# A change to a kernel

A Trainium2 kernel in raw Bass. Each change is traced through the code before it is run; then its result is given, and at the end why.

## The inputs

From the reference program:

~~~python
D_MODEL = 1024
BATCH = 1
SEQ = 256
DEPTH = 2
DEC_BATCH = 8
DEC_SEQ = 1
PAST_LEN = 2048
PAGE_SIZE = 128
N_A_LAYERS = DEPTH // 2
N_B_LAYERS = DEPTH - N_A_LAYERS
ML_HEADS = 4
ML_DK = 128
ML_DV = 256
ML_CHUNK = 128
ML_IN_W = 2 * ML_HEADS * ML_DK + 2 * ML_HEADS * ML_DV + 2 * ML_HEADS
ML_FORGET_BIAS = 3.0
M_INIT = -1e30
MLA_HEADS = 8
NOPE_DIM = 128
ROPE_DIM = 64
V_DIM = 128
Q_LORA = 384
KV_LORA = 256
ROPE_THETA = 10000.0
Q_BLOCK = 128
N_EXPERTS = 64
TOP_K = 8
N_GROUPS = 8
TOPK_GROUPS = 4
EXPERT_FF = 256
SHARED_FF = 256
ROUTED_SCALE = 2.5
EXPERT_BLOCK = 128
NORM_EPS = 1e-6
kernel_name = 'yoco_mlstm_mla_moe_adaln_step'
~~~

The reference program's inputs, by name, type and shape:

~~~text
x_prompt: float32 [1, 256, 1024]
x_sample: float32 [8, 1, 1024]
state_mlstm_C: float32 [1, 8, 4, 128, 256]
state_mlstm_n: float32 [1, 8, 4, 128]
state_mlstm_m: float32 [1, 8, 4]
cache_latent: float32 [160, 128, 256]
cache_krope: float32 [160, 128, 64]
page_table: int32 [8, 16]
c_prompt: float32 [1, 1024]
c_sample: float32 [8, 1024]
w_ada: float32 [2, 1024, 6144]
b_ada: float32 [2, 6144]
g_mix: float32 [2, 1024]
g_ffn: float32 [2, 1024]
w_mlstm_in: float32 [1, 1024, 3080]
b_mlstm_gates: float32 [1, 8]
g_mlstm_head: float32 [1, 1024]
w_mlstm_out: float32 [1, 1024, 1024]
w_ada_kv: float32 [1024, 2048]
b_ada_kv: float32 [2048]
g_kv_in: float32 [1024]
w_dkv: float32 [1024, 320]
g_kv_lat: float32 [256]
w_uk: float32 [256, 8, 128]
w_uv: float32 [256, 8, 128]
w_dq: float32 [1, 1024, 384]
g_q_lat: float32 [1, 384]
w_uq: float32 [1, 384, 1536]
w_mla_out: float32 [1, 1024, 1024]
w_router: float32 [2, 1024, 64]
b_router: float32 [2, 64]
w_exp_gate: float32 [2, 64, 1024, 256]
w_exp_up: float32 [2, 64, 1024, 256]
w_exp_down: float32 [2, 64, 256, 1024]
w_sh_gate: float32 [2, 1024, 256]
w_sh_up: float32 [2, 1024, 256]
w_sh_down: float32 [2, 256, 1024]
g_final: float32 [1024]
~~~

## The kernel

This version passes the check below. Parts that the changes do not touch are left out, as marked.

~~~python
from contextlib import ExitStack
import numpy as np
import concourse.bass as bass
from concourse import mybir
ALU = mybir.AluOpType
ACT = mybir.ActivationFunctionType
F32 = mybir.dt.float32
I32 = mybir.dt.int32
AX_X = mybir.AxisListType.X
P = 128
D = 1024
KC = D // P
TP = 256
TS = 8
T = TP + TS
TPAD = 3 * P
H = 4
DK, DV = 128, 256
L = 128
VA = DV + 1
AH = 8
NOPE, ROPE, VD = 128, 64, 128
QL, CL = 384, 256
PAGES, PAGE = 16, 128
E = 64
FF = 256
# ... lines 27 to 44 left out
YPAD = 8
NOROW = 1 << 20
LCAP = 5 * SLOTS
C_ID, C_STRIU, C_TRIU, C_CAUS, C_ONES = 0, 128, 256, 384, 512
# ... lines 49 to 58 left out
C_FOLD = C_HEAD + 8
C_ROW0 = C_FOLD + E
# ... lines 61 to 68 left out
def constants():
# ... lines 70 to 79 left out
    half = ROPE // 2
# ... lines 81 to 111 left out
    def step(self, ins):
        self.n += 1
        ins.then_inc(self.sem, 1)
        self.eng.wait_ge(self.sem, self.base + self.n)
# ... lines 116 to 118 left out
def rep(ap, axis, n):
    a = ap.unsqueeze(axis)
    shape = list(a.shape)
    shape[axis] = n
    return a.to_broadcast(shape)
def decoder_step(nc, a, outs):
    (y_p, y_s, o_pC, o_pn, o_pm, o_plat, o_pkr, o_sC, o_sn, o_sm, o_slat, o_skr) = outs
    ctx = ExitStack()
    with ctx:
        def sb(name, shape, dt=F32):
            return ctx.enter_context(nc.sbuf_tensor(name, shape, dt))
        NORM = {tag: n + 1 for n, tag in enumerate(("mix0", "ffn0", "mix1", "lat", "ql", "ffn1", "fin"))}
        NORM_SQ = {tag: n + 1 for n, tag in enumerate(("mix0", "lat"))}
        SQ_FROM = {"ffn0": 0, "mix1": 8, "ffn1": 25, "fin": 33}
# ... lines 133 to 145 stand in the diff
        HEAD_S = {tag: n + 1 for n, tag in enumerate(("w0", "w1", "o0", "w2", "o1", "w3", "o2", "o3"))}
        ROUTE_V = {tag: n + 1 for n, tag in enumerate(("lg_out", "mask"))}
        ROUTE_A = {tag: n + 1 for n, tag in enumerate(("sig_exp", "maskT"))}
        ROUTE = {tag: n + 1 for n, tag in enumerate(("logits", "sel_ps", "maskT_ps", "rank_ps"))}
# ... lines 150 to 155 stand in the diff
        def ev(name):
            if name not in sems:
                sems[name] = ctx.enter_context(nc.semaphore("s_" + name))
# ... lines 159 to 164 stand in the diff
        xT = sb("xT", [P, KC, T])
        hT = sb("hT", [P, KC, TPAD])
        xn = sb("xn", [P, KC, T])
# ... lines 168 to 175 left out
        small = sb("small", [P, 512])
# ... lines 177 to 181 left out
        arena = sb("arena", [P, 26880])
        ident = cst[:, C_ID:C_ID + P]
        ones = cst[:, C_ONES:C_ONES + P]
# ... lines 185 to 189 left out
            def take(*shape, parts=P, dt=F32):
                n = int(np.prod(shape))
                v = arena[0:parts, at[0]:at[0] + n]
                at[0] += n
                assert at[0] <= 26880, at[0]
                if dt is not F32:
                    v = v.bitcast(dt)
                if len(shape) > 1:
                    names = "abcd"[:len(shape)]
                    v = v.rearrange(f"p ({' '.join(names)}) -> p {' '.join(names)}",
                                    **{k: s for k, s in zip(names, shape)})
                return v
            return take
        take = carve()
        x_rows = take(3, D)
        c_rows = take(D)
        c_exp = take(72)
        rowA = take(P)
        rowB = take(P)
        take = carve()
# ... lines 210 to 221 left out
        rowsS = take(16, 8, parts=H)
        row_wi = take(L + 24, parts=H)
# ... lines 224 to 232 left out
        s_rows = take(3 * P + 2)
# ... lines 234 to 242 left out
        wi_diag = h_flat[0:H, 768:768 + 100].rearrange("p (h x) -> p h x", h=H)
# ... lines 244 to 280 left out
        take = carve()
# ... lines 282 to 286 left out
        rt = take(9, 3, E)
# ... lines 288 to 292 left out
        w8 = take(3, 8)
# ... lines 294 to 297 left out
        over = take(18, parts=E)
# ... lines 299 to 302 left out
        w_rows = take(TS, 8, parts=TS)
        w64 = take(TS, parts=E)
        row_f = take(E // 2)
        row_i = take(E // 2, dt=I32)
        tok_of = take(NPAIR, dt=I32)
# ... lines 308 to 326 stand in the diff
        latc = [take(PAGES, CL) for _ in range(2)]
        krc = [take(PAGES, ROPE) for _ in range(2)]
        third = ring[:, 0:3, :].rearrange("p s n -> p (s n)")
# ... lines 330 to 404 left out
        def _(sp):
            sp.dma_start(cst[:, 0:C_SEL], a["consts"][:, 0:C_SEL]).then_inc(ev("in_ident"), 16)
            for t in range(2):
                sp.dma_start(x_rows[:, t, :], a["x_prompt"][0, t * P:(t + 1) * P, :]).then_inc(ev("in_x"), 16)
            sp.dma_start(x_rows[0:TS, 2, :], a["x_sample"].rearrange("b s d -> (b s) d")).then_inc(ev("in_x"), 16)
            sp.dma_start(cst[:, C_SEL:], a["consts"][:, C_SEL:]).then_inc(ev("in_cst"), 16)
            for q, (src, k, cols) in enumerate(straight_a):
                if q >= RING:
                    sp.wait_ge(ev("usedA"), q - RING + 1)
                s = (A_SLOT + q) % RING
                dst = slot(s, k, cols) if k > 1 else ring[:, s, :]
                sp.dma_start(dst, src).then_inc(ev(f"loaded{s}"), 16)
            def experts(l, first):
# ... lines 418 to 422 left out
                def gate_up(j, es, wait):
                    for u in range(2):
                        v = pair_slots(l, j, u)
                        for x, w in enumerate((gate, up)):
                            wait("gu", j, u, x)
                            sp.dma_start(v[:, x, :], one(w, es[u])
                                         ).then_inc(ev(f"gu_in{l}_{j}"), 16)
                def downs(j, es, wait, us=(0, 1)):
                    for u in us:
                        wait("dn", j, u, 2)
                        sp.dma_start(pair_slots(l, j, u)[:, 2, :], one(down, es[u])
                                     ).then_inc(ev(f"dn_in{l}_{j}"), 16)
                def steady(step):
                    def wait(what, j, u, x):
                        if u == 0 and x in (0, 2):
                            sp.wait_ge(ev(f"{what}{l}"), step)
# ... lines 439 to 445 left out
                def refill_deep(j, at, step):
                    es = pair_of(at)
                    for u in range(2):
                        v = pair_slots(l, j, u)
                        sp.wait_ge(ev(f"gu{l}"), step + u)
                        for x, w in enumerate((gate, up)):
                            sp.dma_start(v[:, x, :], one(w, es[u])).then_inc(ev(f"gu_in{l}_{j}"), 16)
                        sp.wait_ge(ev(f"dn{l}"), step + u)
                        sp.dma_start(v[:, 2, :], one(down, es[u])).then_inc(ev(f"dn_in{l}_{j}"), 16)
                gate_up(0, (0, 1), first)
                downs(0, (0, 1), first)
                sp.wait_ge(ev("table"), 4 * l + TABLE["experts"])
# ... lines 458 to 468 left out
                sp.wait_ge(ev("table"), 4 * l + TABLE["experts_all"])
# ... lines 470 to 472 left out
                with sp.Fori(DEEP_A + 2, DEEP_B) as i:
# ... lines 474 to 478 left out
                sp.wait_ge(ev("table"), 4 * l + TABLE["over_experts"])
                n = sp.value_load(niter[0:1, l:l + 1], min_val=ITERS, max_val=ITER_MAX)
                with sp.Fori(DEEP_B + 2, n) as i:
                    for j in range(2):
# ... lines 483 to 491 stand in the diff
                if j == 1:
                    sp.wait_ge(ev("usedA"), N_A - RING + 3 * u + x + 1)
                elif what == "gu" and u == 0 and x == 0:
                    sp.wait_ge(ev("x_out"), KC)
                    sp.wait_ge(ev("stored"), 64)
                    sp.wait_ge(ev("mem_stored"), 16 * H)
            n0 = experts(0, first_a)
            for q, (src, k, cols) in enumerate(tiles_b):
                s = (B_SLOT + q) % RING
                if q < RING:
                    sp.wait_ge(ev("dn0" if s % 3 == 2 else "gu0"), n0 * 2 + 1)
                elif q in behind_cache:
                    sp.wait_ge(ev("s_av"), 6)
                else:
                    sp.wait_ge(ev("usedB"), q - RING + 1)
                sp.dma_start(slot(s, k, cols) if k > 1 else ring[:, s, :], src).then_inc(ev(f"loaded{s}"), 16)
            def first_b(what, j, u, x):
                if j == 1:
                    sp.wait_ge(ev("usedB"), N_B - RING + 3 * u + x + 1)
                elif what == "gu" and u == 0 and x == 0:
                    sp.wait_ge(ev("x1_out"), KC)
                    sp.wait_ge(ev("stored1"), 64)
            experts(1, first_b)
        @block.scalar
        def _(act):
            A = nc.scalar
            chain = Chain(act, ev("act_steps"))
            def load(dst, src, what):
                act.dma_start(dst, src).then_inc(ev(what), 16)
# ... lines 521 to 539 left out
            A.activation(c_exp, ps[:, 0, 0:72], ACT.Exp, scale=-1.0).then_inc(ev("act_done"), 1)
# ... lines 541 to 561 left out
            act.wait_ge(ev("vec_done"), VEC["gate_abs"])
# ... lines 563 to 565 left out
            A.activation(rowsS[:, 4, :], rowsS[:, 3, :], ACT.Ln, bias=one_col[0:H]).then_inc(ev("act_done"), 1)
            for m in range(24):
# ... lines 568 to 572 left out
                if m == 8:
                    act.wait_ge(ev("h_ready"), H_READY["mix0"])
                    load(c_a, c_in[:, 0:16, :], "in_c0")
                    load(c_x, c_in[:, 16:20, :], "in_c1")
# ... lines 577 to 586 stand in the diff
            load(c_h, c_in[:, 20:32, :], "in_c2")
            def head_weights(h):
# ... lines 589 to 595 stand in the diff
                                       bias=small[:, 4 + 4 * t + h:5 + 4 * t + h], scale=-1.0)
                    if t == 0:
                        chain.mark(ins)
                ins.then_inc(ev("head_scalar"), 1)
# ... lines 600 to 618 left out
            act.wait_ge(ev("vec_done"), VEC["s_num"])
            A.activation(spare, num, ACT.Square, accum_out=ssq9[:, 8:9]).then_inc(ev("act_done"), 1)
            act.wait_ge(ev("vec_done"), VEC["norm_t"])
            chain.step(A.activation(rs9, t9, ACT.Ln, bias=eps_col, scale=1.0 / DV))
            A.activation(rs9, rs9, ACT.Exp, scale=-0.5).then_inc(ev("act_done"), 1)
            turn_out(4)
            norm_root("ffn0", 2, D, 1)
            def moe_act(l):
# ... lines 627 to 642 left out
                A.activation(maskT, ps[0:E, 1, 0:T], ACT.Copy, accum_out=over[:, 0:1]).then_inc(ev("route_act"), 1)
# ... lines 644 to 647 left out
                act.sem_inc(ev(f"y_out{l}"), 1)
                def pair(i, j):
                    act.wait_ge(ev(f"gu{l}"), i * 2 + (j + 2))
                    A.activation(sg[:, j, :], ps[:, 2 + j, 0:FF], ACT.Silu).then_inc(ev(f"silu{l}"), 1)
                    act.wait_ge(ev(f"hbT_ps{l}"), i * 2 + (j + 1))
                    A.activation(hbT[:, j, :], ps[:, 6, 0:2 * P], ACT.Copy).then_inc(ev(f"hbT{l}"), 1)
                    act.wait_ge(ev(f"dn{l}"), i * 2 + (j + 2))
                    if not (isinstance(i, int) and i == 0):
                        act.wait_ge(ev(f"y_stored{l}_{j}"), i * 16)
                    A.activation(yb[:, j, :], ps[:, 4:6, :].rearrange("p a n -> p (a n)"),
                                 ACT.Copy).then_inc(ev(f"y_out{l}"), 1)
# ... lines 659 to 712 left out
            def cache_out(b, g):
                act.wait_ge(ev("c_turned"), b * 10 + (g + 1))
                dst = latcT[:, g // 4, (g % 4) * 512:(g % 4 + 1) * 512] if g < 8 else krcT[:, (g - 8) * 512:(g - 7) * 512]
                A.activation(dst, ps[:, cache_bank(b, g), :], ACT.Copy).then_inc(ev("c_out_a"), 1)
# ... lines 717 to 722 left out
            def unit_turned(n):
                act.wait_ge(ev("p_turned"), n + 1)
                half = lambda v: v.rearrange("p (j k) -> p j k", j=2)[:, :, 0:P * (n // 4 + 1)]
# ... lines 726 to 755 left out
            for t in range(3):
                n_t = P if t < 2 else TS
# ... lines 758 to 761 left out
                dst = y_p[0, t * P:(t + 1) * P, :] if t < 2 else y_s.rearrange("b s d -> (b s) d")
# ... lines 763 to 765 left out
        def _(pe):
            def mm(out, lhsT, rhs, start=True, stop=True):
                return nc.tensor.matmul(out, lhsT, rhs, start=start, stop=stop)
# ... lines 769 to 826 left out
            pe.wait_ge(ev("vec_done"), VEC["cs_rows"])
# ... lines 828 to 841 left out
            def projections(ph, tiles, rhs, free, between=False, norm=None, ahead={}, behind={}):
                m = 0
                for q in range(tiles):
                    w = next_tile(KC, 256)
                    for j in range(2):
# ... lines 847 to 855 left out
                        ins.then_inc(ev(("used" if j else "half") + ph), 1)
# ... lines 857 to 872 left out
            def columns():
                pe.wait_ge(ev("vec_done"), VEC["wi_diag"])
# ... lines 875 to 880 left out
            def sequence_rows():
                pe.wait_ge(ev("vec_done"), VEC["pads"])
# ... lines 883 to 885 left out
                for j in range(2):
                    ins = mm(ps[:, 5, 3 * P + j:3 * P + j + 1], dot_pad[:, j].rearrange("p h b -> p (h b)"), ones[:, 0:1])
                ins.then_inc(ev("pe_done"), 1)
            def kv_rows(g):
# ... lines 890 to 892 left out
                for c in range(4):
                    ins = tr(ps[:, 3 + g % 2, c * P:(c + 1) * P], projT[:, c0 + c, t * L:(t + 1) * L])
                ins.then_inc(ev("kv_tok_ps"), 1)
            projections("A", 12, hT, "proj_out", between=True, ahead={14: columns, 20: sequence_rows},
                        behind={17 + g: (lambda g=g: kv_rows(g)) for g in range(6)})
# ... lines 898 to 904 stand in the diff
                    pe.wait_ge(ev("head_scalar"), HEAD_S[f"w{h - 2}"])
                sel = cst[0:H, C_SEL + h * P:C_SEL + (h + 1) * P]
                bank = ps[:, h % 2]
                mm(bank[:, 0:2 * L], sel, gr[:, 8, :], True, False)
                for t in range(2):
                    ins = mm(bank[:, t * L:(t + 1) * L], ident, cst[:, C_PAST:C_PAST + P], False, t == 1)
                ins.then_inc(ev("head_tensor"), 1)
                mm(ps[:, 2, 2 * L:3 * L], sel, row_wi[:, 0:L])
                for t in range(2):
                    ins = mm(ps[:, 2, t * L:(t + 1) * L], projT[:, 4 + h, t * L:(t + 1) * L],
                             projT[:, h, t * L:(t + 1) * L])
# ... lines 916 to 922 left out
            def head_rows(h):
# ... lines 924 to 926 left out
                else:
                    pe.wait_ge(ev("vec_done"), VEC["s_rows"])
                    pe.wait_ge(ev("act_done"), ACTS["em_cols"])
# ... lines 930 to 950 left out
            for b in range(TS):
# ... lines 952 to 967 left out
                if b == 1:
                    tr(ps[0:H * TS, 6, 0:P], n_new)
                    tr(ps[0:H, 6, P:2 * P], small[:, 16:20]).then_inc(ev("pe_done"), 1)
            ada(1)
            for h in range(H):
                for t in range(2):
                    pe.wait_ge(ev("vec_done"), VEC[f"diag{(2 * h + t) // 3}"])
# ... lines 975 to 983 left out
            pe.wait_ge(ev("vec_done"), VEC["mix_h"])
            projections("A", 4, hh, "x_out", norm="ffn0")
            def moe_pe(l, ph):
# ... lines 987 to 1016 left out
                pe.wait_ge(ev("aux_in"), 5 * l + AUX_IN["keys"])
                mm(ps[0:E, 7, 0:E], ones[0:E, 0:E], cmp).then_inc(ev("aux_ps"), 1)
                mm(ps[0:E, 2, 0:T], striu, maskT, True, False)
                mm(ps[0:E, 2, 0:T], ones[0:1, 0:E], cst[0:1, C_ROW0:C_ROW0 + T], False, True).then_inc(ev("route_ps"), 1)
                pe.wait_ge(ev("aux_in"), 5 * l + AUX_IN["order"])
                mm(ps[0:1, 7, E:2 * E], cst[0:E, C_EXP:C_EXP + 1], order).then_inc(ev("aux_ps"), 1)
# ... lines 1023 to 1032 left out
                pe.sem_inc(ev(f"dn{l}"), 1)
# ... lines 1034 to 1047 left out
                def pair(i, j, buf, loads, deep=None):
                    pe.wait_ge(ev(f"xgT{l}"), i * 2 + (j + 2))
                    pe.wait_ge(ev(f"hb{l}"), i * 2 + (j + 1))
                    pe.wait_ge(ev(f"gu_in{l}_{buf}"), loads * 64)
# ... lines 1052 to 1063 left out
                    pe.wait_ge(ev(f"gath{l}_{1 - j}"), i * 16 + 16 * (j + 1))
# ... lines 1065 to 1068 left out
                    pe.wait_ge(ev(f"hb{l}"), i * 2 + (j + 3))
# ... lines 1070 to 1074 left out
                    pe.wait_ge(ev(f"y_out{l}"), i * 2 + (j + 1))
                    pe.wait_ge(ev(f"dn_in{l}_{buf}"), loads * 32)
# ... lines 1077 to 1088 left out
                    ins.then_inc(ev(f"dn{l}"), 1)
                def count_blocks():
                    pe.wait_ge(ev("aux_in"), 5 * l + AUX_IN["over"])
# ... lines 1092 to 1097 left out
                def block_table():
                    pe.wait_ge(ev("aux_in"), 5 * l + AUX_IN["last"])
                    mm(ps[0:1, 7, 0:E], ones[0:E, 0:1], cmp).then_inc(ev("aux_ps"), 1)
                def sample_weights():
                    pe.wait_ge(ev("aux_in"), 5 * l + AUX_IN["w_rows"])
                    mm(ps[0:E, 7, 0:TS], w_rows.rearrange("p t k -> p (t k)"), ident[0:TS, 0:TS]).then_inc(ev("aux_ps"), 1)
# ... lines 1104 to 1113 left out
                pe.wait_ge(ev(f"gath{l}_0"), 16)
                pe.wait_ge(ev("sh_silu"), 2 * l + 1)
                pe.wait_ge(ev(f"xgT{l}"), 1)
# ... lines 1117 to 1137 left out
                over_rows()
                for j in range(2):
                    pair(DEEP_B, j, 1, DEEP_B, deep=j)
# ... lines 1141 to 1146 stand in the diff
                    for j in range(2):
                        pair(i, j, j, i)
                pe.wait_ge(ev(f"xgT{l}"), n * 2 + 2)
                pe.wait_ge(ev(f"y_out{l}"), n * 2 + 1)
                nc.tensor.nop(nofuse=True)
                def out_of(t, c):
                    return ps[:, 2 * t + c // 4, (c % 4) * P:(c % 4 + 1) * P] if t < 2 else ps[:, 4, c * TS:(c + 1) * TS]
                for t in range(2):
                    for g in range(2):
                        mm(ps[:, 2 * t + g, :].rearrange("p (c n) -> p c n", c=4), ident,
                           shT[:, 4 * g:4 * g + 4, t * P:(t + 1) * P], True, False)
# ... lines 1158 to 1164 stand in the diff
                    pe.wait_ge(ev(f"y_in{q}"), 16 * (l + 1))
                    for x, k in enumerate(TE_K):
                        if k // 4 == half:
# ... lines 1168 to 1174 stand in the diff
                squares = SQ_FROM["fin" if l else "mix1"]
                pe.wait_ge(ev("sq_chunk"), squares + 1)
                for c in range(KC):
                    mm(ps[:, 5, TP:T], ones, xn[:, c, TP:T], c == 0, False)
                for x in range(2 * KC):
                    t, c = divmod(x, KC)
                    pe.wait_ge(ev("sq_chunk"), squares + 2 + x)
                    ins = mm(ps[:, 5, t * P:(t + 1) * P], ones, xn[:, c, t * P:(t + 1) * P], False, x == 2 * KC - 1)
# ... lines 1183 to 1204 left out
            pe.wait_ge(ev("vec_done"), VEC["kr_raw"])
# ... lines 1206 to 1216 left out
            pe.wait_ge(ev("vec_done"), VEC["lat_T"])
            pe.wait_ge(ev("vec_done"), VEC["kr_T"])
# ... lines 1219 to 1231 left out
            pe.wait_ge(ev("vec_done"), VEC["ql_T"])
# ... lines 1233 to 1277 left out
            pe.wait_ge(ev("vec_done"), VEC["q_rope"])
# ... lines 1279 to 1415 left out
            pe.wait_ge(ev("vec_done"), VEC["y_T"])
# ... lines 1417 to 1424 left out
        def _(dve):
# ... lines 1426 to 1429 left out
            dve.wait_ge(ev("act_done"), ACTS["c_exp"])
# ... lines 1431 to 1443 left out
            def square(tag, dst, src):
                V.tensor_tensor(dst, src, src, ALU.mult).then_inc(ev("norm_sq"), 1)
# ... lines 1446 to 1497 left out
            dve.wait_ge(ev("act_done"), ACTS["gate_ln"])
# ... lines 1499 to 1517 left out
            V.tensor_tensor(u_rows, i_rows, b_rows, ALU.subtract).then_inc(ev("vec_done"), 1)
            dve.wait_ge(ev("vec_done"), VEC["rows_u"])
# ... lines 1520 to 1528 left out
            step(V.scalar_tensor_tensor(out=rowsS[:, 6, :], in0=rowsS[:, 5, :], scalar=0.0, in1=rowsS[:, 4, :],
                                        op0=ALU.min, op1=ALU.subtract))
            step(V.tensor_tensor(rowsS[:, 7, :], rowsS[:, 6, :], rowsS[:, 0, :], ALU.add))
            step(V.tensor_tensor(rowsS[:, 8, :], rowsS[:, 7, :], rowsS[:, 1, :], ALU.max))
            ch.mark(V.tensor_tensor(rowsS[:, 10, :], rowsS[:, 7, :], rowsS[:, 8, :], ALU.subtract))
            ch.mark(V.tensor_tensor(rowsS[:, 11, :], rowsS[:, 1, :], rowsS[:, 8, :], ALU.subtract))
            V.tensor_scalar(rowsS[:, 12, :], rowsS[:, 8, :], -1.0, None, ALU.mult).then_inc(ev("vec_done"), 1)
            mod_add(1)
            qs = projT[:, 0:4, TP:T]
# ... lines 1538 to 1544 stand in the diff
                ch.mark(V.memset(pad, 0.0))
            ch.mark(V.memset(v_tok[:, :, :, DV:VA], 1.0))
# ... lines 1547 to 1553 stand in the diff
                                 bcs[:, :, 1:25].rearrange("p h (x b) -> p x h b", x=3),
                                 rep(cst[:, C_SEQ:C_SEQ + 32].rearrange("p (h b) -> p h b", h=H), 1, 3), ALU.mult))
            step(V.tensor_reduce(wcol, w_pick, AX_X, ALU.add))
            ch.mark(V.tensor_tensor(em9[:, 8:9], wcol[:, 2:3], cst[:, C_SPARE:C_SPARE + 1], ALU.add))
# ... lines 1558 to 1575 left out
            V.tensor_copy(cidx[:, :], ptf[:, :]).then_inc(ev("vec_done"), 1)
# ... lines 1577 to 1603 left out
            for h in range(H):
# ... lines 1605 to 1624 left out
                V.tensor_copy(small[:, 16 + h:17 + h], mem[:, h, DV:VA]).then_inc(ev("head_vector"), 1)
            for b in range(TS):
# ... lines 1627 to 1631 left out
                if b == 2:
                    dve.wait_ge(ev("pe_done"), PES["n_ps"])
                    V.tensor_copy(nrow[0:H * TS, :], ps[0:H * TS, 6, 0:P]).then_inc(ev("n_rows"), 1)
                    V.tensor_copy(small[0:H, 32:32 + P], ps[0:H, 6, P:2 * P]).then_inc(ev("n_rows"), 1)
# ... lines 1636 to 1647 left out
            dve.wait_ge(ev("act_done"), ACTS["head_ssq"])
            step(V.tensor_tensor(t9, ssq9, r9, ALU.mult))
            V.tensor_tensor(t9, t9, r9, ALU.mult).then_inc(ev("vec_done"), 1)
            dve.wait_ge(ev("act_done"), ACTS["head_rs"])
# ... lines 1652 to 1669 left out
            def add_gated(ph, half0, used0, gate, free):
                for m in range(KC):
                    dve.wait_ge(ev(("used" if m % 2 else "half") + ph), (used0 if m % 2 else half0) + m // 2 + 1)
# ... lines 1673 to 1683 left out
            def moe_dve(l, ph):
# ... lines 1685 to 1760 left out
                V.tensor_scalar(cmp, ident[0:E, 0:E], key, None, ALU.mult).then_inc(ev("aux_in"), 1)
# ... lines 1762 to 1770 left out
                V.tensor_scalar(order[:, 0:SEQ], cst[0:E, C_IOTA:C_IOTA + SEQ], place_n, single, ALU.is_equal, ALU.mult
                                ).then_inc(ev("aux_in"), 1)
# ... lines 1773 to 1783 left out
                dve.wait_ge(ev("aux_ps"), 8 * l + AUX_PS["rows"])
                row_numbers(6, SEQ // 2)
                tokens_out(0, 0, 2 * DEEP_A).then_inc(ev("idx"), 1)
                rows_out(0, 0, 2 * DEEP_A).then_inc(ev("idx"), 1)
# ... lines 1788 to 1794 left out
                dve.sem_inc(ev(f"hb{l}"), 2)
                dve.sem_inc(ev(f"xgT{l}"), 1)
# ... lines 1797 to 1799 left out
                V.tensor_copy(xg_cols(0), xg_ps).then_inc(ev(f"xgT{l}"), 1)
                def pair(i, j):
                    dve.wait_ge(ev(f"silu{l}"), i * 2 + (j + 1))
                    V.tensor_tensor(hb[:, j, :].rearrange("r (k p) -> r k p", k=2),
                                    sg[:, j, :].rearrange("r (p k) -> r k p", k=2),
                                    ps[:, 2 + j, FF:2 * FF].rearrange("r (p k) -> r k p", k=2), ALU.mult
                                    ).then_inc(ev(f"hb{l}"), 1)
                    dve.wait_ge(ev(f"xgT_ps{l}"), i * 2 + (j + 3))
                    V.tensor_copy(xg_cols(1 - j), xg_ps).then_inc(ev(f"xgT{l}"), 1)
# ... lines 1809 to 1815 left out
                def blocks_over():
# ... lines 1817 to 1825 left out
                    V.tensor_tensor(first, blocks, extra, ALU.subtract).then_inc(ev("aux_in"), 1)
                    dve.wait_ge(ev("aux_in"), 5 * l + AUX_IN["over"])
                def blocks_placed():
                    dve.wait_ge(ev("aux_ps"), 8 * l + AUX_PS["over"])
# ... lines 1830 to 1834 left out
                    V.tensor_scalar(cmp, cst[0:E, C_IOTA:C_IOTA + E], last, None, ALU.is_ge).then_inc(ev("aux_in"), 1)
# ... lines 1836 to 1847 left out
                def block_experts():
                    dve.wait_ge(ev("aux_ps"), 8 * l + AUX_PS["over_experts"])
                    step(V.tensor_scalar(small[0:1, 264:264 + E], ps[0:1, 7, 0:E], float(E - 1), None, ALU.min))
                    V.tensor_copy(blk_e[0:1, l, E:NBLK], small[0:1, 264:264 + NBLK - E]).then_inc(ev("table"), 1)
                def weights(t):
                    n_t = P if t < 2 else TS
# ... lines 1854 to 1857 left out
                def weights_out():
                    V.tensor_tensor(w_rows, rep(ident[0:TS, 0:TS], 2, 8), rep(w8[0:TS, 2, :], 1, TS), ALU.mult
                                    ).then_inc(ev("aux_in"), 1)
# ... lines 1861 to 1863 left out
                for i in range(8):
                    for j in range(2):
# ... lines 1866 to 1879 left out
                        elif p == 6:
                            dve.wait_ge(ev("aux_ps"), 8 * l + AUX_PS["w64"])
# ... lines 1882 to 1897 left out
                        pair(i, j)
                dve.wait_ge(ev("table"), 4 * l + TABLE["over_experts"])
                n = dve.value_load(niter[0:1, l:l + 1], min_val=ITERS, max_val=ITER_MAX)
# ... lines 1901 to 1910 stand in the diff
                        y_k = y_part[q][:, k % 4, :]
                        if k == 0:
                            ins = V.tensor_scalar(acc[:, t, :], y_k, w8[:, t, k:k + 1], None, ALU.mult)
                        else:
                            dve.wait_ge(ev("acc"), done)
                            ins = V.scalar_tensor_tensor(out=acc[:, t, :], in0=y_k, scalar=w8[:, t, k:k + 1],
                                                         in1=acc[:, t, :], op0=ALU.mult, op1=ALU.add)
# ... lines 1918 to 1930 stand in the diff
                for q in range(3):
                    add_y(q)
                add_x(0)
# ... lines 1934 to 1963 left out
            V.tensor_copy(krr, ps[0:ROPE, 4, 0:T]).then_inc(ev("vec_done"), 1)
# ... lines 1965 to 1970 left out
            dve.wait_ge(ev("vec_done"), VEC["kr_raw"])
# ... lines 1972 to 1975 left out
            V.tensor_tensor(krT[:, 0:T], krT[:, 0:T], krr, ALU.add).then_inc(ev("vec_done"), 1)
# ... lines 1977 to 2001 left out
            dve.wait_ge(ev("vec_done"), VEC["q_rope"])
# ... lines 2003 to 2006 left out
            V.tensor_tensor(prod[0:ROPE, 2], qd[0:ROPE, 2], rep(krT[:, TP:T], 2, 32), ALU.mult).then_inc(ev("vec_done"), 1)
            def cache_out(b, g):
                dve.wait_ge(ev("c_turned"), b * 10 + (g + 1))
                dst = latcT[:, g // 4, (g % 4) * 512:(g % 4 + 1) * 512] if g < 8 else krcT[:, (g - 8) * 512:(g - 7) * 512]
                V.tensor_copy(dst, ps[:, cache_bank(b, g), :]).then_inc(ev("c_out_d"), 1)
# ... lines 2012 to 2034 left out
            V.tensor_scalar(stat[0:32, 2, :], ps[0:32, 7, 256:256 + TS], ATT_SCALE, None, ALU.mult).then_inc(ev("vec_done"), 1)
# ... lines 2036 to 2048 left out
                    V.tensor_scalar(stat[:, 0, :], top, ATT_SCALE, None, ALU.mult).then_inc(ev("vec_done"), 1)
# ... lines 2050 to 2066 left out
            V.tensor_tensor(own, stat_T[:, 2 * P:2 * P + 32], top_all, ALU.subtract).then_inc(ev("vec_done"), 1)
# ... lines 2068 to 2074 left out
            V.tensor_tensor(by_group(diff), by_group(diff), rep(mass[:, P:P + 32], 1, 4), ALU.mult).then_inc(ev("vec_done"), 1)
# ... lines 2076 to 2093 left out
        def _(pool):
            def store(dst, src, what):
                pool.dma_start(dst, src).then_inc(ev(what), 16)
# ... lines 2097 to 2120 left out
            def moe_pool(l):
                def gather(u, b, count):
                    nc.gpsimd.tensor_copy(gidx[:, u:u + 1], tok_of[:, bass.ds(b, 1)]).then_inc(ev(f"pidx{l}"), 1)
                    pool.wait_ge(ev(f"pidx{l}"), count)
                    nc.gpsimd.nop(nofuse=True)
                    nc.gpsimd.indirect_dma_start(
                        out=xg[:, u, :], out_offset=None, in_=h_rows,
                        in_offset=bass.IndirectOffsetOnAxis(ap=gidx[:, u:u + 1], axis=0),
                        bounds_check=T - 1, oob_is_err=False).then_inc(ev(f"gath{l}_{u}"), 16)
                def scatter(u, b, count):
                    nc.gpsimd.tensor_copy(didx[:, u:u + 1], row_of[:, bass.ds(b, 1)]).then_inc(ev(f"pidx{l}"), 1)
                    pool.wait_ge(ev(f"pidx{l}"), count)
                    nc.gpsimd.nop(nofuse=True)
# ... lines 2134 to 2145 stand in the diff
                for u in range(2):
                    pool.wait_ge(ev(f"xgT_ps{l}"), u + 1)
                    gather(1 - u, u + 1, u + 2)
# ... lines 2149 to 2169 stand in the diff
            pool.wait_ge(ev("sq_chunk"), SQ_FROM["ffn1"])
            pool.wait_ge(ev("vec_done"), VEC["cache_idx"])
            lat_rows = a["cache_latent"].rearrange("n (r t) c -> (n r) (t c)", r=8)
            kr_rows = a["cache_krope"].rearrange("n (r t) c -> (n r) (t c)", r=8)
            for b in range(TS):
# ... lines 2175 to 2178 left out
                for dst, src in ((latc, lat_rows), (krc, kr_rows)):
                    nc.gpsimd.indirect_dma_start(
                        out=dst[b % 3].rearrange("p t c -> p (t c)"), out_offset=None, in_=src,
                        in_offset=bass.IndirectOffsetOnAxis(ap=cidx[:, b:b + 1], axis=0)).then_inc(ev(f"cache{b % 3}"), 16)
# ... lines 2183 to 2217 left out
~~~

## The check

Each version is built for the chip and then run in the instruction-level simulator with its race detector on. The run must end, and the outputs must be finite and agree with the reference within bounds. A version can fail by a data race, a semaphore race, a deadlock, NaN or inf, wrong values, a read of memory that it has not written, or a refusal by the build. The simulator fills memory that was never written with NaN and refuses most reads of bytes that still belong to an earlier tile.

## Change 1, to the kernel above

~~~diff
--- before.py
+++ after.py
@@ -133,13 +133,13 @@
         FED = 25
         H_READY = {tag: n + 1 for n, tag in enumerate(("mix0", "kv", "mix1"))}
         VEC = {tag: n + 1 for n, tag in enumerate((
-            "cs_rows", "gate_abs", "rows_u", "rows_m", "wi_diag", "pads", "cache_idx", "s_rows", "s_num", "norm_t",
+            "cs_rows", "gate_abs", "rows_u", "rows_m", "wi_diag", "u_cols", "pads", "cache_idx", "s_rows", "s_num", "norm_t",
             "diag0", "diag1", "diag2", "mix_h",
             "kr_raw", "lat_T", "kr_T", "ql_T", "q_rope", "self_in", "self_out", "stat_in", "stat_diff", "stat_wts", "head_wts", "dec_o",
             "y_T"))}
         PES = {tag: n + 1 for n, tag in enumerate((
             "gates", "nT_ps", "cols_ps", "s_rows_ps", "n_ps", "h_T0", "h_T1", "h_T2", "h_T3", "h_Ts", "kr_rot", "lat_tok_ps", "self_ps", "stat_ps", "wts_ps", "dec_ps"))}
-        ACTS = {tag: n + 1 for n, tag in enumerate(("c_exp", "gate_ln", "em_cols", "head_ssq", "head_rs"))}
+        ACTS = {tag: n + 1 for n, tag in enumerate(("c_exp", "gate_ln", "row_exp", "row_exps", "em_cols", "head_ssq", "head_rs"))}
         HEAD_T = {tag: n + 1 for n, tag in enumerate((
             "bc0", "sc0", "c0", "bc1", "sc1", "o0", "c1", "bc2", "sc2", "o1", "c2", "bc3", "sc3", "o2", "c3", "o3"))}
         HEAD_V = {f"{tag}{h}": 5 * h + n + 1 for h in range(H) for n, tag in enumerate(("qw", "ka", "s", "c1_", "mem"))}
@@ -150,6 +150,7 @@
         AUX_IN = {tag: n + 1 for n, tag in enumerate(("keys", "order", "over", "last", "w_rows"))}
         AUX_PS = {tag: n + 1 for n, tag in enumerate((
             "keys", "experts", "rows", "over", "over_experts", "w64", "deep_rows", "over_rows"))}
+        ACC_T = {tag: n + 1 for n, tag in enumerate(("rows", "kept", "t0", "t1"))}
         IDX = {tag: n + 1 for n, tag in enumerate(("first_tok", "first_row", "others", "deep", "over"))}
         TABLE = {tag: n + 1 for n, tag in enumerate(("experts", "experts_all", "niter", "over_experts"))}
         sems = {}
@@ -159,6 +160,7 @@
             return sems[name]
         h_rows = nc.dram_tensor("h_rows", [T, D], F32, kind="Internal").ap()
         y_tok = nc.dram_tensor("y_tok", [YPAD + 8 * T, D], F32, kind="Internal").ap()
+        w_tok = nc.dram_tensor("w_tok", [YPAD + 8 * T, 1], F32, kind="Internal").ap()
         ps = ctx.enter_context(nc.psum_tensor("ps", [P, 8, 512], F32))
         ring = sb("ring", [P, RING, TILE])
         cst = sb("cst", [P, NCONST])
@@ -308,19 +310,25 @@
         row_of = take(NPAIR, dt=I32)
         gidx = take(2, dt=I32)
         didx = take(2, dt=I32)
+        kidx = take(2, dt=I32)
+        kept_tok = take(2)
+        kept_w = take(2)
+        zeros = hT.rearrange("p c n -> p (c n)")[:, 0:D]
         rows = take(4, D)
         h_row = rows[:, 0:3, :]
         lgT = rows[:, 3, 0:TPAD]
         xg = rows[:, 0:2, :]
         yb = rows[:, 2:4, :]
         xgT = take(2, KC, P)
-        sg = take(2, FF)
-        hb = take(2, FF)
+        sg_hb = take(4 * FF)
+        sg = sg_hb[:, 0:2 * FF].rearrange("p (j n) -> p j n", j=2)
+        hb = sg_hb[:, 2 * FF:].rearrange("p (j n) -> p j n", j=2)
+        w_kept = sg_hb[:, 0:2 * T].rearrange("p (j n) -> p j n", j=2)
         hbT = take(2, FF)
         tail = take(RING * TILE)
         ring_b = tail.rearrange("p (s n) -> p s n", s=RING)
         y_part = [tail[:, q * 4 * D:(q + 1) * 4 * D].rearrange("p (k n) -> p k n", k=4) for q in range(3)] + [rows]
-        y_64 = xgT[0:E].rearrange("p j c n -> p (j c n)")[:, 0:D]
+        y_64 = rt[0:E].rearrange("p a t e -> p (a t e)")[:, 0:D]
         acc = hT.rearrange("p c n -> p (c n)")[:, 0:2 * D].rearrange("p (t n) -> p t n", t=2)
         TE_K = (3, 6, 7)
         take = carve()
@@ -483,9 +491,12 @@
                         refill(j, 4 * i + (2 * j - 4), i * 2 + j)
                 sp.wait_ge(ev("y_ready"), l + 1)
                 sp.dma_start(y_64, y_tok[YPAD + 8 * TP:, :]).then_inc(ev("y_in4"), 16)
+                sp.wait_ge(ev(f"dn{l}"), n * 2)
                 for q in range(4):
                     t, half = divmod(q, 2)
                     src = y_tok[YPAD + 8 * P * t:YPAD + 8 * P * (t + 1), :].rearrange("(p k) n -> p k n", k=8)
+                    if q == 3:
+                        sp.wait_ge(ev("accT"), 4 * l + ACC_T["kept"])
                     sp.dma_start(y_part[q], src[:, 4 * half:4 * half + 4, :]).then_inc(ev(f"y_in{q}"), 16)
                 return n
             def first_a(what, j, u, x):
@@ -577,10 +588,10 @@
                 if m == 11:
                     act.wait_ge(ev("vec_done"), VEC["rows_m"])
                     A.activation(row_wi[:, 0:L], gr[:, 8, L:2 * L], ACT.Exp, bias=small[0:H, 2:3], scale=-1.0
-                                 ).then_inc(ev("row_exps"), 1)
-                    A.activation(row_wi[:, L:L + 24], rowsS[:, 10:13, :], ACT.Exp).then_inc(ev("row_exps"), 1)
+                                 ).then_inc(ev("act_done"), 1)
+                    A.activation(row_wi[:, L:L + 24], rowsS[:, 10:13, :], ACT.Exp).then_inc(ev("act_done"), 1)
                 if m == 15:
-                    act.wait_ge(ev("u_cols"), 1)
+                    act.wait_ge(ev("vec_done"), VEC["u_cols"])
                     A.activation(em9[:, 0:8].rearrange("p (h t) -> p h t", h=H),
                                  ps[:, 6, 108:116].rearrange("p (t h) -> p h t", t=2), ACT.Exp, scale=-1.0
                                  ).then_inc(ev("act_done"), 1)
@@ -589,7 +600,7 @@
                 if h >= 2:
                     act.wait_ge(ev("head_vector"), HEAD_V[f"s{h - 2}"])
                 else:
-                    act.wait_ge(ev("u_cols"), 1)
+                    act.wait_ge(ev("vec_done"), VEC["u_cols"])
                 act.wait_ge(ev("head_tensor"), HEAD_T[f"bc{h}"])
                 for t in range(2):
                     ins = A.activation(wmat[:, h % 2, t, :], ps[:, h % 2, t * L:(t + 1) * L], ACT.Exp,
@@ -898,7 +909,7 @@
             def head_start(h):
                 if h == 0:
                     pe.wait_ge(ev("proj_out"), 24)
-                    pe.wait_ge(ev("row_exps"), 2)
+                    pe.wait_ge(ev("act_done"), ACTS["row_exps"])
                 else:
                     pe.wait_ge(ev("head_vector"), HEAD_V[f"s{h - 1}"])
                 if h >= 2:
@@ -1141,6 +1152,8 @@
                 with pe.Fori(DEEP_B + 1, E // 4) as i:
                     for j in range(2):
                         pair(i, j, j, i)
+                pe.wait_ge(ev("idx"), 5 * l + IDX["over"])
+                mm(ps[:, 7, 0:T], ones[0:1, :], cst[0:1, C_ROW0:C_ROW0 + T]).then_inc(ev("accT"), 1)
                 pe.wait_ge(ev("table"), 4 * l + TABLE["over_experts"])
                 n = pe.value_load(niter[0:1, l:l + 1], min_val=ITERS, max_val=ITER_MAX)
                 with pe.Fori(E // 4, n) as i:
@@ -1158,7 +1171,13 @@
                 mm(ps[:, 4, 0:KC * TS].rearrange("p (c n) -> p c n", c=KC), ident, shT[:, :, TP:T], True, False)
                 pe.wait_ge(ev("y_in4"), 16 * (l + 1))
                 for c in range(KC):
-                    ins = mm(out_of(2, c), y_64[:, c * P:(c + 1) * P], w64, False, c == KC - 1)
+                    mm(out_of(2, c), y_64[:, c * P:(c + 1) * P], w64, False, False)
+                pe.wait_ge(ev("acc"), 12 * l + 2)
+                for j in range(2):
+                    for c in range(KC):
+                        for t in range(2):
+                            mm(out_of(t, c), yb[:, j, c * P:(c + 1) * P], w_kept[:, j, t * P:(t + 1) * P], False, False)
+                        ins = mm(out_of(2, c), yb[:, j, c * P:(c + 1) * P], w_kept[:, j, TP:T], False, j == 1 and c == KC - 1)
                 ins.then_inc(ev("accT"), 1)
                 for q in range(4):
                     t, half = divmod(q, 2)
@@ -1168,7 +1187,7 @@
                             for c in range(KC):
                                 mm(out_of(t, c), y_part[q][:, k % 4, c * P:(c + 1) * P], diag[:, 3 * t + x, :], False, False)
                     if half:
-                        pe.wait_ge(ev("acc"), 10 * l + 5 * (t + 1))
+                        pe.wait_ge(ev("acc"), 12 * l + 2 + 5 * (t + 1))
                         for c in range(KC):
                             ins = mm(out_of(t, c), acc[:, t, c * P:(c + 1) * P], ident, False, c % 4 == 3)
                         ins.then_inc(ev("accT"), 1)
@@ -1538,7 +1557,7 @@
             ks = projT[:, 4:8, TP:T]
             vs = projT[:, 8:16, TP:T].rearrange("p (h j) b -> p h j b", j=2)
             by_head = lambda v: v.rearrange("p (b h) -> p h b", h=H)
-            dve.wait_ge(ev("row_exps"), 2)
+            dve.wait_ge(ev("act_done"), ACTS["row_exps"])
             V.tensor_tensor(wi_diag, rep(row_wi[:, L - 1:L + 24], 1, H), rep(ident[0:H, 0:H], 2, 25), ALU.mult
                             ).then_inc(ev("vec_done"), 1)
             for pad in (ks_pad, v_pad, dot_pad):
@@ -1547,7 +1566,7 @@
             dve.wait_ge(ev("pe_done"), PES["cols_ps"])
             ch.mark(V.tensor_copy(bcs.rearrange("p h x -> p (h x)"), ps[:, 6, 0:100]))
             ch.mark(V.tensor_copy(nT, ps[:, 2, 300:332]))
-            V.tensor_copy(small[:, 4:12], ps[:, 6, 100:108]).then_inc(ev("u_cols"), 1)
+            V.tensor_copy(small[:, 4:12], ps[:, 6, 100:108]).then_inc(ev("vec_done"), 1)
             dve.wait_ge(ch.sem, ch.n)
             wi, wa = bcs[:, :, 1:9], bcs[:, :, 9:17]
             step(V.tensor_tensor(w_pick.rearrange("p x (h b) -> p x h b", h=H),
@@ -1901,10 +1920,17 @@
                 with dve.Fori(E // 4, n) as i:
                     for j in range(2):
                         pair(i, j)
+                dve.wait_ge(ev("kept_in"), 64 * (l + 1))
+                step(V.tensor_scalar(kidx, kidx, 3, None, ALU.arith_shift_right))
+                step(V.tensor_scalar(kept_tok, kidx, 8.0, None, ALU.mult))
+                dve.wait_ge(ev("accT"), 4 * l + ACC_T["rows"])
+                for j in range(2):
+                    V.tensor_scalar(w_kept[:, j, :], ps[:, 7, 0:T], kept_tok[:, j:j + 1], kept_w[:, j:j + 1],
+                                    ALU.is_equal, ALU.mult).then_inc(ev("acc"), 1)
                 def add_y(q):
                     t, half = divmod(q, 2)
                     dve.wait_ge(ev(f"y_in{q}"), 16 * (l + 1))
-                    done = 10 * l + 5 * t + 3 * half
+                    done = 12 * l + 2 + 5 * t + 3 * half
                     for k in range(4 * half, 4 * half + 4):
                         if k in TE_K:
                             continue
@@ -1918,13 +1944,13 @@
                         ins.then_inc(ev("acc"), 1)
                         done += 1
                 def add_x(t):
-                    dve.wait_ge(ev("accT"), 3 * l + t + 2)
+                    dve.wait_ge(ev("accT"), 4 * l + ACC_T[f"t{t}"])
                     cols = slice(t * P, (t + 1) * P)
                     for c in range(KC):
                         V.scalar_tensor_tensor(out=xT[:, c, cols], in0=ps[:, 2 * t + c // 4, (c % 4) * P:(c % 4 + 1) * P],
                                                scalar=modT[:, k0 + 40 + c, 0:1], in1=xT[:, c, cols],
                                                op0=ALU.mult, op1=ALU.add).then_inc(ev("act_fed"), 1)
-                dve.wait_ge(ev("accT"), 3 * l + 1)
+                dve.wait_ge(ev("accT"), 4 * l + ACC_T["kept"])
                 step(V.tensor_tensor(shT[:, :, TP:T], ps[:, 4, 0:64].rearrange("p (c n) -> p c n", n=TS),
                                      modT[:, k0 + 40:k0 + 48, 1:9], ALU.mult))
                 V.tensor_tensor(xT[:, :, TP:T], xT[:, :, TP:T], shT[:, :, TP:T], ALU.add).then_inc(ev("act_fed"), 1)
@@ -2134,12 +2160,26 @@
                     nc.gpsimd.indirect_dma_start(
                         out=y_tok, out_offset=bass.IndirectOffsetOnAxis(ap=didx[:, u:u + 1], axis=0),
                         in_=yb[:, u, :], in_offset=None, bounds_check=YPAD + 8 * T - 1, oob_is_err=False).then_inc(ev(f"y_stored{l}_{u}"), 16)
-                def step(i):
+                def step(i, more=0):
                     for u in range(2):
                         pool.wait_ge(ev(f"xgT_ps{l}"), i * 2 + (u + 1))
-                        gather(1 - u, i * 2 + (u + 1), i * 4 + 2 * u)
+                        gather(1 - u, i * 2 + (u + 1), i * 4 + (2 * u + more))
                         pool.wait_ge(ev(f"y_out{l}"), i * 2 + u)
-                        scatter(u, i * 2 + (u - 2), i * 4 + (2 * u + 1))
+                        scatter(u, i * 2 + (u - 2), i * 4 + (2 * u + 1 + more))
+                def rows_kept(n):
+                    for u in range(2):
+                        nc.gpsimd.tensor_copy(kidx[:, u:u + 1], row_of[:, bass.ds(n * 2 + (u - 2), 1)]).then_inc(ev(f"pidx{l}"), 1)
+                    pool.wait_ge(ev(f"pidx{l}"), 4 * (E // 4 - 1) + 1)
+                    nc.gpsimd.nop(nofuse=True)
+                    pool.wait_ge(ev("w_stored"), 48 * (l + 1))
+                    for u in range(2):
+                        nc.gpsimd.indirect_dma_start(
+                            out=kept_w[:, u:u + 1], out_offset=None, in_=w_tok,
+                            in_offset=bass.IndirectOffsetOnAxis(ap=kidx[:, u:u + 1], axis=0),
+                            bounds_check=YPAD + 8 * T - 1, oob_is_err=False).then_inc(ev("kept_in"), 16)
+                        nc.gpsimd.indirect_dma_start(
+                            out=y_tok, out_offset=bass.IndirectOffsetOnAxis(ap=kidx[:, u:u + 1], axis=0),
+                            in_=zeros, in_offset=None, bounds_check=YPAD + 8 * T - 1, oob_is_err=False).then_inc(ev("kept_in"), 16)
                 pool.wait_ge(ev("h_stored"), 48 * l + 48)
                 pool.wait_ge(ev("idx"), 5 * l + IDX["first_tok"])
                 gather(0, 0, 1)
@@ -2149,21 +2189,25 @@
                 pool.wait_ge(ev("idx"), 5 * l + IDX["others"])
                 with pool.Fori(1, DEEP_A - 1) as i:
                     step(i)
+                pool.wait_ge(ev("aux_in"), 5 * l + AUX_IN["w_rows"])
+                for t in range(3):
+                    n_t = P if t < 2 else TS
+                    dst = w_tok[YPAD + 8 * P * t:YPAD + 8 * (P * t + n_t), :].rearrange("(p k) o -> p (k o)", k=8)
+                    store(dst, w8[0:n_t, t, :], "w_stored")
+                nc.gpsimd.memset(kept_w, 0.0).then_inc(ev(f"pidx{l}"), 1)
+                nc.gpsimd.memset(zeros, 0.0).then_inc(ev(f"pidx{l}"), 1)
                 pool.wait_ge(ev("idx"), 5 * l + IDX["deep"])
                 with pool.Fori(DEEP_A - 1, E // 4 - 1) as i:
-                    step(i)
+                    step(i, 2)
                 pool.wait_ge(ev("idx"), 5 * l + IDX["over"])
                 pool.wait_ge(ev("table"), 4 * l + TABLE["over_experts"])
                 n = pool.value_load(niter[0:1, l:l + 1], min_val=ITERS, max_val=ITER_MAX)
+                rows_kept(n)
                 with pool.Fori(E // 4 - 1, n) as i:
-                    step(i)
+                    step(i, 4)
                 for u in range(2):
-                    pool.wait_ge(ev(f"y_out{l}"), n * 2 + u)
-                    scatter(u, n * 2 + (u - 2), n * 4 + u)
-                pool.wait_ge(ev(f"gath{l}_0"), n * 16 + 16)
-                pool.wait_ge(ev(f"xgT{l}"), n * 2 + 2)
-                for u in range(2):
-                    pool.wait_ge(ev(f"y_stored{l}_{u}"), n * 16)
+                    pool.wait_ge(ev(f"y_stored{l}_{u}"), n * 16 + (-16))
+                pool.wait_ge(ev("kept_in"), 64 * (l + 1))
                 nc.gpsimd.nop(nofuse=True)
                 pool.sem_inc(ev("y_ready"), 1)
             moe_pool(0)
~~~

### Trace

1. Hunks in order.
- `VEC` gains "u_cols" between "wi_diag" and "pads"; `ACTS` gains "row_exp", "row_exps" before "em_cols".
- `ACC_T`: rows=1, kept=2, t0=3, t1=4.
- New DRAM `w_tok`.
- Arena: `kidx`, `kept_tok`, `kept_w`; `zeros` aliases `hT[:, 0:D]`; `w_kept` aliases `sg`/`hb`; `y_64` moves from `xgT` to `rt`.
- SP: waits on `dn{l}` ≥ 2n before the `y_part` loads, on `accT` "kept" before q=3.
- ACT, PE, DVE: `row_exps` folds into `act_done`, `u_cols` into `vec_done`.
- PE: a matmul into `ps[:, 7, 0:T]` that increments `accT`; matmuls `yb` × `w_kept` into banks 0-4; `acc` waits renumbered.
- DVE: shift of `kidx`, `kept_tok`, two `w_kept` writes from bank 7; `acc`, `accT` renumbered.
- POOL: `step(i, more)`, `rows_kept`, `w_tok` stores, two memsets; the final two scatters and the `gath`, `xgT` waits are removed.

2. Folded semaphores. ACT increments `act_done` in code order: c_exp 1, gate_ln 2, the two `row_wi` activations 3 and 4, `em9` 5. That matches `ACTS`. DVE: wi_diag 5, then the `small[:, 4:12]` copy 6, then "pads" 7; the pads increment is left out, and the memsets of the pads only carry `ch.mark`. The order in the printed lines agrees with `VEC`.

3. `acc` and `accT`. Per layer, `acc` gets 2 from `w_kept` plus 5 per t (k=0,1,2 and k=4,5), 12 in all. `done` for q=0..3 is 2, 5, 7, 10, and PE waits for 7 and 12. `accT` gets rows, kept, t0, t1, four per layer. Counts are consistent.

4. `pidx`. Before the loops: 1, 2, 3. `step(1)` counts 4..7, `step(i)` ends at 4i+3. Two memsets add 2, so `more=2`; the last trip i=14 ends at 56+3+2=61. `rows_kept` adds two copies, reaching 63, and `step(15, 4)` starts at 60+4=64, which is right. The wait in `rows_kept` is `4 * (E // 4 - 1) + 1` = 61. Does 61 cover the copies? It does not: 61 is already met by the last scatter of trip 14, and the copies are 62 and 63. So `pool.wait_ge(pidx, 61)` passes while `tensor_copy(kidx[:, u:u + 1], ...)` may be in flight. The following `nop` is a sequencer instruction, and the Trainium skill, page "PSUM — Partial Sum Buffer", states that such an instruction waits only for dispatch of earlier ones, not completion. `w_stored` ≥ 48 concerns other bytes. The four indirect DMAs then read `kidx` as offsets. In `gather` and `scatter` the wait names the count of the copy itself; here it falls two short. The Trainium skill, page "GPSIMD Engine Reference", warns that consecutive Pool instructions are no barrier and that completion gates only a waiter on the semaphore. The write of `kidx` and its read by the DMA are unordered: a data race on every schedule that reaches trip 14's end.

5. Memsets. `memset(kept_w)` and `memset(zeros)` are covered by later `pidx` waits before `rows_kept`, so their readers are ordered. Against earlier readers of `hT`, the only new wait is `aux_in` "w_rows"; the last readers of `hT` (shared expert, router) are left out. `acc` overwrites `hT[:, 0:D]` after `y_in`, which follows `y_ready`, which follows `kept_in` ≥ 64: the zero scatter has finished by then.

6. Bank 7. The new matmul writes `ps[:, 7, 0:T]` after `idx` "over", which DVE raises after reading the over rows; the bank of those rows is left out. `block_experts` reads `ps[0:1, 7, 0:E]` and increments `table` "over_experts", and PE waits for that only after the new matmul. Whether `idx` "over" comes later on DVE than that copy is in lines 1866-1897, left out. Whether PE's `pair` writes bank 7 later is left out as well. Open.

7. `w_kept` over `sg`/`hb`. It spans columns 0:528: `sg[0]`, `sg[1]` and 16 columns of `hb[0]`. DVE's last `pair` read `sg[:, 1]` and wrote `hb[:, 1]`; the `step` calls on `kidx` follow on the same engine. PE reads `hb[:, 0]` to transpose it. DVE's last `pair(n-1, 1)` waits `xgT_ps` ≥ 2n+2, and PE's last pair has `wait_ge(hb, i*2+(j+3))` between; the transposes are left out. ACT wrote `hbT` for pair (n-1, 0) earlier than its silu of (n-1, 1), after `hbT_ps`, and DVE waited on that silu, so the transpose counted by that `hbT_ps` value precedes; which `hb` half it names is not printed.

8. `kidx` in place. DVE waits `kept_in` ≥ 64(l+1), the full count of four DMAs, before shifting, so the DMA reads are done. A shift of an int32 with an immediate on VectorE, then an fp32 output from int32: the Trainium skill does not say whether the builder accepts `arith_shift_right` in this form. Values: row = 8 + 8·tok + k, shifted and times 8 gives 8 + 8·tok, compared with the `C_ROW0` row, whose content is left out. Empty rows (`NOROW`) match nothing, and `kept_w` stays 0.

9. SP loads. `y_64` in `rt` (9·3·64 = 1728 ≥ 1024 columns, 64 partitions) loads after `y_ready`. `y_ready` now needs `y_stored` ≥ 16(n-1): `step(i)` scatters once per u for i=1..n-1, so the count is reached. `dn` has one initial increment plus one per pair, ending at 2n+1. SP waits for 2n, so the down matmuls of pair (n-1, 1) may still run while `y_part[0..2]` load into `tail`, which is `ring_b`. Whether that pair's down weights lie in `tail` depends on `pair_slots`, left out. `y_part[3]` is `rows`, holding `xg` and `yb`; SP waits "kept", which follows PE's reads of `yb` and PE's waits `xgT` ≥ 2n+2, `y_out` ≥ 2n+1. The removed `gath_0` wait: PE's last pair waits `gath_0` ≥ 16(n-1)+32 = 16n+16, so that gather is done too.

10. Accumulation. The new matmuls use start=False onto banks 0-4 opened by the `shT` matmuls; N=128 or 8, K=128, operands in SBUF. `yb` rows come from gathered `xg`; rows skipped by the bounds check hold earlier data, finite if earlier written, times weight 0. `yb[:, j]` is last written by ACT in pair (n-1, j), after `y_stored` ≥ 16(n-1). `w_tok` rows 0:8 are never written; they are read only if `row_of` names them, which is left out. No wait cycle: `kept_in` needs only POOL progress, and "rows" precedes PE's last loop. Arena growth is 6 words; the total cannot be formed.

11. Weighing. Certain on the printed lines: step 4, the `pidx` wait of 61 against copies numbered 62 and 63, leaving the indirect DMAs' read of `kidx` unordered with its write, met in layer 0 before trip 15. Possible and resting on unseen lines: a refusal of the shift at build, bank 7, the `hT` memset, the `dn` wait of 2n; the three races among these would give the same class of failure. The forecast is a data race.

Verdict before the run: it fails with a data race (chance of passing: 14 in 100).

### Result

The version failed with a data race.

~~~text
RaceCondition: Single-core race (core 0)
READ(arena) without proper synchronization with prior op WRITE(arena) which is Pool instruction #151, but this READ is only synchronized with Pool instructions through #149.
Prior Instruction I-9691 :  PL TensorCopy out=[dt.int32@arena_set+6609:[[26880, 128], [1, 1]]] in=[dt.int32@arena_set:R[Pool_tmp_9698][[26880, 128], [1, 1]]]  update:S[s_pidx0]++1
Current Instruction I-9712 :  PL DMACopy out=[dt.float32@arena_set+6613:[[26880, 128], [1, 1]]] in=[dt.float32@w_tok_set:[[1, 2120], [1, 1]], dt.int32@arena_set+6609:[[26880, 128], [1, 1]], R[Pool_val_2119_9710]] queue=qPoolDynamic mode=Copy oob_is_err=False cce_op=AluOpType.bypass single_packet=False ant_dge_precooked=False  update:S[s_kept_in]+=16
~~~

## Trying a fix

Step 4 found it. I-9691, Pool #151, is the u=0 copy into `kidx` at arena+6609; I-9712 is the first `kept_w` gather, output at 6613, reading those offsets. The wait for 61 reaches only #149. The bound must be 63, both copies included.

~~~diff
--- before.py
+++ after.py
@@ -2170,5 +2170,5 @@
                     for u in range(2):
                         nc.gpsimd.tensor_copy(kidx[:, u:u + 1], row_of[:, bass.ds(n * 2 + (u - 2), 1)]).then_inc(ev(f"pidx{l}"), 1)
-                    pool.wait_ge(ev(f"pidx{l}"), 4 * (E // 4 - 1) + 1)
+                    pool.wait_ge(ev(f"pidx{l}"), 4 * (E // 4 - 1) + 3)
                     nc.gpsimd.nop(nofuse=True)
                     pool.wait_ge(ev("w_stored"), 48 * (l + 1))
~~~

Trip 14 ends at 61, and the two copies bring `pidx` to 63, so the new wait covers both and all four indirect DMAs follow it. It needs only earlier Pool work, so it cannot deadlock, and `step(15, 4)` still starts at 64. What remains is what the race may have hidden, such as the shift of `kidx`, bank 7, the memset over `hT`, the reuse of `sg_hb`, and the `dn` wait of 2n. The printed counts favour a pass. Chance of passing: 82 in 100.

The patched version ran through, but was refused by a rule of the check.

~~~text
negative_wait: it waits on a semaphore against a negative constant, or a register that may be negative, for which a chip waits for ever: leave such a wait out: ['Pool_tmp_10164', 'Pool_tmp_9799']
~~~

### A second try, on top of the first

The first cause and patch held: the `kidx` race is gone and the version ran through. A refusal it had hidden now shows. The message names two Pool registers, `Pool_tmp_9799` and `Pool_tmp_10164`, but no line; likely there is one per layer. The only printed Pool wait whose bound is a register plus a negative constant is the change's `n * 16 + (-16)` on `y_stored{l}_{u}`. The other negative term in Pool, `(u - 2)`, selects a column and is no wait. The count itself is right: `step(i)` issues scatter number i, so n-1 scatters give 16(n-1). A repair has to wait for that count without a subtraction. At the end of trip i the count is `i * 16`; on the last trip, i = n-1, it is the same number.

~~~diff
--- before.py
+++ after.py
@@ -2206,6 +2206,6 @@
                 with pool.Fori(E // 4 - 1, n) as i:
                     step(i, 4)
-                for u in range(2):
-                    pool.wait_ge(ev(f"y_stored{l}_{u}"), n * 16 + (-16))
+                    for u in range(2):
+                        pool.wait_ge(ev(f"y_stored{l}_{u}"), i * 16)
                 pool.wait_ge(ev("kept_in"), 64 * (l + 1))
                 nc.gpsimd.nop(nofuse=True)
~~~

The bound `i * 16` starts at 240 and has no negative term. Each scatter it counts has been issued before the wait, so no deadlock arises, and the last trip keeps the order before `y_ready`. The last trip must be i = n-1, which needs n of 16 or more; the PE loops that reach `E // 4` first suggest it. The first try ran through, so data and values probably hold. The main risk is that the unnamed registers belong to another wait. Chance of passing: 88 in 100.

The patched version passed the check.

The run confirms both repairs together; the patched version was not run on a chip. The wait for 63 cures the race. The second hunk replaces a bound that the check refused and, if the last trip of the last Pool loop is i = n-1, keeps the final count. It also adds a wait for both scatters in every trip of that loop, so the next trip's gathers are issued only after them, which the refusal did not ask for. The loop's trip count and the owner of the refused registers rested on left-out lines; the pass bears out the latter.

## Why change 1 failed

The nearest rule is in the Trainium skill, page "GPSIMD Engine Reference": program order does not order the Q7 cores against each other, so a Pool instruction that reads partitions which another core wrote in an earlier one needs a wait on the producer's completion semaphore. Here the indirect DMAs take their offsets from `kidx`, which earlier Pool instructions wrote, and no wait before them covers those writes; the detector reports that read whichever core wrote the bytes. In the passing kernel, `gather` and `scatter` kept the order by waiting for their own copy's `count`.

The second fault has another rule: the check refuses a semaphore wait against a constant that is negative or a register that may be, since a chip would wait for ever on a negative bound. The bound `n * 16` had no negative term before the change. For every `n` of 1 or more, `n * 16 + (-16)` is not negative, and `n` is loaded with `min_val=ITERS`, whose value is left out. So the printed lines show no wait on which a chip would hang, and as far as they show, the second hunk only quiets the check on this point.

Whether a chip would be harmed by the first fault too was not run.

The trace in hindsight. Step 4 decided the first failure. Step 9 found the count of 16(n-1) reachable, which holds, but did not ask whether its form `n * 16 + (-16)` would be accepted.

The version reached the simulator, so the build accepts `arith_shift_right`, which closes that doubt of step 8. Steps 5, 6, 7 and 9 left open the `zeros` memset over `hT`, the matmul into `ps[:, 7, 0:T]`, `w_kept` over `hb`, and the `dn{l}` wait of `n * 2`. These lines stand unchanged in the patched version, and the check found no race there. Step 10's doubt on `w_tok` rows 0:8 did not show either: they are still left unwritten by the printed lines, and the outputs passed.

To carry over. When a change adds increments to a counted semaphore such as `pidx` between loops, recount to the value that the new writer itself produces, and check that the wait in front of each reader, such as an indirect DMA, reaches at least the count of the last write that it reads. Check also that no wait's bound is a negative constant or a register that may be negative; a bound with a subtracted term, such as `n * 16 + (-16)`, can be refused even where its value at run time is not negative.
